# A change to a kernel

A Trainium2 kernel in raw Bass. Each change is traced through the code before it is run; then its result is given, and at the end why.

## The inputs

From the reference program:

~~~python
D_MODEL = 2048
BATCH = 1
SEQ = 256
DEPTH = 2
DEC_BATCH = 8
DEC_SEQ = 4
PAST_LEN = 2048
PAGE_SIZE = 128
HEAD_DIM = 128
H_A = 4
H_B = 4
H_C = 8
D_A = H_A * HEAD_DIM
D_B = H_B * HEAD_DIM
D_C = H_C * HEAD_DIM
D_MIX = D_A + D_B + D_C
D_FF = 4 * D_MODEL
CONV_W = 4
CHUNK = 64
ROPE_BASE = 10000.0
GATE_SOFTCAP = 15.0
NORM_EPS = 1e-6
IN_SPLITS = (D_A, D_A, D_A, D_A, H_A, H_A, D_B, D_B, D_B, D_B, D_C, D_C, D_C, D_C, H_C, H_C)
N_IN = 4 * D_A + 2 * H_A + 4 * D_B + 4 * D_C + 2 * H_C
kernel_name = 'hybrid_mlstm_retention_gdn_decoder_step'
_drawn_inputs = setup_inputs
def setup_inputs(seed: int = 0) -> dict:
    key = jax.random.key(seed)
    ks = jax.random.split(key, 24)
    f32 = jnp.float32
    nrm = lambda k, shape, s: jax.random.normal(k, shape, f32) * s
    gain = lambda k, n: 1.0 + 0.02 * jax.random.normal(k, (DEPTH, n), f32)
    dt = jnp.exp(jax.random.uniform(ks[20], (DEPTH, H_C), f32, math.log(1e-3), math.log(1e-1)))
    gate_bias = jnp.concatenate([
        -1.0 + 0.1 * jax.random.normal(ks[21], (DEPTH, H_A), f32),
        jnp.linspace(3.0, 6.0, H_A, dtype=f32)[None, :] + 0.1 * jax.random.normal(ks[22], (DEPTH, H_A), f32)], axis=-1)
    return {
        'x_prompt': nrm(ks[0], (BATCH, SEQ, D_MODEL), 1.0),
        'x_sample': nrm(ks[1], (DEC_BATCH, DEC_SEQ, D_MODEL), 1.0),
        'state_mlstm_C': nrm(ks[2], (DEPTH, DEC_BATCH, H_A, HEAD_DIM, HEAD_DIM), 0.3),
        'state_mlstm_n': nrm(ks[3], (DEPTH, DEC_BATCH, H_A, HEAD_DIM), 0.3),
        'state_mlstm_m': nrm(ks[4], (DEPTH, DEC_BATCH, H_A), 0.5),
        'state_ret_S': nrm(ks[5], (DEPTH, DEC_BATCH, H_B, HEAD_DIM, HEAD_DIM), 0.5),
        'state_gdn_S': nrm(ks[6], (DEPTH, DEC_BATCH, H_C, HEAD_DIM, HEAD_DIM), 0.1),
        'state_gdn_conv': nrm(ks[7], (DEPTH, DEC_BATCH, CONV_W - 1, 3 * D_C), 1.0),
        'norm_mix_pre': gain(ks[8], D_MODEL),
        'norm_mix_post': gain(ks[9], D_MODEL),
        'norm_mlp_pre': gain(ks[10], D_MODEL),
        'norm_mlp_post': gain(ks[11], D_MODEL),
        'w_in': nrm(ks[12], (DEPTH, D_MODEL, N_IN), D_MODEL ** -0.5),
        'mlstm_gate_bias': gate_bias,
        'gdn_conv_w': nrm(ks[13], (DEPTH, CONV_W, 3 * D_C), CONV_W ** -0.5),
        'gdn_A_log': jnp.log(jax.random.uniform(ks[14], (DEPTH, H_C), f32, 1.0, 16.0)),
        'gdn_dt_bias': dt + jnp.log(-jnp.expm1(-dt)),
        'norm_mlstm': gain(ks[15], D_A),
        'norm_ret': gain(ks[16], D_B),
        'norm_gdn': gain(ks[17], HEAD_DIM),
        'w_out': nrm(ks[18], (DEPTH, D_MIX, D_MODEL), D_MIX ** -0.5),
        'w_up': nrm(ks[19], (DEPTH, D_MODEL, D_FF), D_MODEL ** -0.5),
        'w_down': nrm(ks[23], (DEPTH, D_FF, D_MODEL), D_FF ** -0.5),
    }
def setup_inputs(seed=0):
    import zlib
    import numpy as np
    out = dict(_drawn_inputs(seed))
    spreads = {}
    factors = {'norm_mlp_pre': 2.786,
     'norm_mlp_post': 3.193,
     'norm_mlstm': 28.154,
     'norm_ret': 25.849,
     'norm_gdn': 20.699,
     'norm_mix_post': 2.853}
    for name, (base, spread) in spreads.items():
        noise = np.random.default_rng([zlib.crc32(name.encode()), seed]).standard_normal(out[name].shape)
        drawn = base * np.exp(spread * noise) if base else spread * noise
        out[name] = __import__('jax').numpy.asarray(drawn.astype(out[name].dtype))
    for name, factor in factors.items():
        out[name] = (out[name] * factor).astype(out[name].dtype)
    return out
~~~

## The kernel

This version passes the check below. Parts that the changes do not touch are left out, as marked.

~~~python
from contextlib import ExitStack
import numpy as np
import concourse.bass as bass
from concourse import mybir
F32 = mybir.dt.float32
F32R = mybir.dt.float32r
ACT = mybir.ActivationFunctionType
ALU = mybir.AluOpType
DEPTH = 2
D_MODEL = 2048
D_FF = 4 * D_MODEL
HD = 128
SEQ = 256
NB = 8
DS = 4
NS = NB * DS
T = SEQ + NS
TILES = ((0, 128, 128), (128, 256, 128), (256, 288, 32))
NC_ = D_MODEL // HD
H_C, H_B, H_A = 8, 4, 4
HEADS = H_C + H_B + H_A
SCALE = HD ** -0.5
# ... lines 23 to 29 left out
LEVELS = 5
# ... lines 31 to 35 left out
CO = CB_N - (CONVW - 1)
# ... lines 37 to 42 left out
ROOT_SLOT, INVERSE_SLOT, READ_SLOT = 5, 8, 10
# ... lines 44 to 50 left out
SIDE_BY_SIDE = [(t % 2, t // 2) for t in range(16)] + [divmod(t, 8) for t in range(16, SLOTS)]
JOINED = [(0, kk) for kk in range(7)] + [(1, kk) for kk in range(7)] + [(0, 7), (1, 7)] + [divmod(t, 8) for t in range(16, SLOTS)]
def shape_constants():
# ... lines 54 to 73 left out
    fold = (i[:, None] % NS == np.arange(NS)).astype(f)
# ... lines 75 to 105 left out
def build(nc, d):
    with ExitStack() as ctx:
        def sb(name, shape, dt=F32):
            return ctx.enter_context(nc.sbuf_tensor(name, shape, dt))
        sems = {}
        def sem(name):
            if name not in sems:
                sems[name] = ctx.enter_context(nc.semaphore(name))
            return sems[name]
        X = sb("X", [128, NC_, T])
# ... lines 116 to 124 left out
        ONES = sb("ONES", [128, HD])
        S, RS = sb("S", [128, T]), sb("RS", [128, T])
# ... lines 127 to 141 left out
        CUR = sb("CUR", [128, 3, 4])
# ... lines 143 to 152 left out
        XT = scratch([128, T])
# ... lines 154 to 156 left out
        TR = scratch([128, 4, HD])
# ... lines 158 to 161 left out
        DX = scratch([128, T])
        QK2 = scratch([128, 2, T])
        assert ybase[0] <= NC_ * T
        KS4, VS4 = XT[:, 0:HD], XT[:, HD:2 * HD]
        NX, NX_S = DX, Y[:].rearrange("p c t -> p (c t)")[:, dx_at + SEQ:dx_at + SEQ + HD]
        CB = sb("CB", [128, 3, CB_N])
        CB0 = CB[:, :, 0:CONVW - 1]
        AE = sb("AE", [128, 6, CO])
        ACC, EE = AE[:, 0:3], AE[:, 3:6]
        QKG = sb("QKG", [128, 2, T])
        AM = sb("AM", [128, T])
        SC = sb("SC", [128, 416])
        PMS = sb("PMS", [128, T + HD])
        PM, S1 = PMS[:, 0:T], PMS[:, T:T + HD]
        XM, XM_S = PM, PMS[:, SEQ:SEQ + HD]
        RHS = sb("RHS", [128, 2, HD])
        SMALLS = sb("SMALLS", [128, HD])
        SMALL = SMALLS[:, 0:2 * NS].rearrange("p (a b) -> p a b", b=NS)
        SQH, LG, GATE = [sb(n, [128, T]) for n in ("SQH", "LG", "GATE")]
        HHD, YY = AM, PM
        HHD_C, YY_C = QKG[:, 0], QKG[:, 1]
# ... lines 183 to 188 stand in the diff
        EXTI, EXTM = [a[0:H_A].rearrange("p a b -> p (a b)")[:, 0:EXT] for a in (COLA, COLB)]
        EXTF = AE[0:H_A, 2, 0:EXT]
        ROWB, ROWA, GU, CSUM = [yf[:, 1568 + j * T:1568 + (j + 1) * T] for j in range(4)]
        GT, IG, F0 = DX, QKG[:, 0], QKG[0:H_A, 1]
        MC, AR, EM = [cbf[0:H_A, CB_N * j + CONVW - 1:CB_N * j + CONVW - 1 + T] for j in range(3)]
        IR = AE[0:H_A, 5, 0:T]
        GWC = [c[:].rearrange("p a b -> p (a b)")[:, 0:NC_ // 2 * NS].rearrange("p (c m) -> p c m", m=NS) for c in (COLA, COLB)]
# ... lines 196 to 198 left out
        PABCD = ctx.enter_context(nc.psum_tensor("PABCD", [128, 4, 512], F32))
        PE_ = ctx.enter_context(nc.psum_tensor("PE_", [128, 512], F32))
        PF = ctx.enter_context(nc.psum_tensor("PF", [128, 512], F32))
        PA, PB, PC, PD = [PABCD[:, i] for i in range(4)]
# ... lines 203 to 245 left out
                    quad(base + 12 + 8 * q + j, "down_last", l, (q + 1, j))
                after_mlp(l)
        def two_at_once(kind, l):
            return kind == "up_first" or kind == "first" and l > 0
        def bank(kind, l, s):
# ... lines 251 to 258 stand in the diff
        def halves(a, lev):
            return a[:, 0:HD].rearrange("p (a g c) -> p a g c", a=2, c=FIRST_BLOCK * 2 ** lev)
        def read_number(kind, l, x):
            return l * (H_B + H_A - 1) + x[2] + (H_B if kind == "mls" else 0)
        def ul_before(l, kind, q):
# ... lines 264 to 284 left out
        def _(sp):
            def load(c, unit):
                k = slice(4 * c, 4 * c + 4)
                src = d["w"][unit, :, k] if isinstance(unit, int) else d["w"][bass.ds(unit, 1), :, k].rearrange("a p k m -> p (a k) m")
                sp.dma_start(RAW[c][:], src).then_inc(sem(f"raw_in{c}"), 16)
            for c in range(4):
                k = slice(4 * c, 4 * c + 4)
                sp.dma_start(X[:, k], d["x"][:, k]).then_inc(sem(f"x_in{c}"), 16)
# ... lines 293 to 314 left out
            for g in range(8):
                sp.wait_ge(sem("x_updated"), 2 * (16 * DEPTH + g + 1))
                k = slice(2 * g, 2 * g + 2)
                sp.dma_start(d["y"][:, k], X[:, k]).then_inc(sem("y_stored"), 16)
            sp.wait_ge(sem("y_stored"), 16 * 8)
        @block.gpsimd
        def _(pool):
# ... lines 322 to 333 left out
            def head(n, at, next_at, par):
# ... lines 335 to 342 left out
                pool.dma_start(one("sout", at)[:, HD:], CDEC.rearrange("p b e -> p (b e)")).then_inc(sem("state_out"), 16)
# ... lines 344 to 407 left out
        def _(pe):
            def mm(out, lhsT, rhs, start=True, stop=True):
                return nc.tensor.matmul(out, lhsT, rhs, start=start, stop=stop, skip_group_check=True)
            def turn(out, in_):
                return nc.tensor.transpose(out, in_, IDENT)
            def unit_part(Q, t, kind, l, x, joined):
                s, kk = JOINED[t] if joined else SIDE_BY_SIDE[t] if two_at_once(kind, l) else divmod(t, 8)
                hi, lo = (UH, UL) if kind in ("out", "down", "down0", "down_last") else (HH, HL)
                psum = bank(kind, l, s)[:, 0:T]
                if kk == 0 and not (two_at_once(kind, l) and s >= 2):
                    pe.wait_ge(sem("psum_read"), 4 * Q + s + 1)
                if kk % 2 == 0:
                    pe.wait_ge(sem("lo_ready"), 16 * Q + 4 * s + kk // 2 + 1)
                for k in (2 * kk, 2 * kk + 1):
# ... lines 422 to 429 left out
                    mm(psum, WH[s % 2][:, k], lo[:, k], False, False)
                    last = mm(psum, WL[s % 2][:, k], hi[:, k], False, k == NC_ - 1)
                if kk == 7:
                    last.then_inc(sem("unit_done"), 1)
                if joined and kk == 5 and s < 2:
# ... lines 435 to 457 stand in the diff
                mm(PC[:, 0:T], ONES[:], SQSUM, True, False)
                pe.wait_ge(sem("output_squares"), 2 * (NC_ * e + NC_ - 1) + 1)
                mm(PC[:, 0:T], ONES[:], SQ[:, 3], False, True).then_inc(sem("output_summed"), 1)
            def gate_part(t, kind, l):
                if kind != "first":
                    return
                group = divmod(t - 3, 4) if l else divmod(t - 9, 2)
                if group[1] == 0 and 0 <= group[0] < 4:
# ... lines 466 to 471 left out
                    for j in range(4):
                        i = mm(PD[NS * j:NS * j + NS, 0:T], GWC[k // 8][:, k % 8 + j], X[:, k + j], k == 0, k == NC_ - 4)
                    if k == NC_ - 4:
                        i.then_inc(gate("proj", 0)[0], 1)
                if t == 18:
                    pe.wait_ge(*gate("z", l))
                    pe.wait_ge(sem("constants_in"), 16 * len(con))
                    mm(PD[:, 0:T], con["c_apart"][:], GE).then_inc(gate("apart", 0)[0], 1)
            def gates(t, k, l, x):
                n, nk = x[0], x[1]
                if k == 1 and t == 0:
# ... lines 483 to 489 left out
                    for dst, src in ((PE_, ROWA), (PF, ROWB)):
                        for j in range(2):
                            turn(dst[:, j * HD:(j + 1) * HD], src[:, j * HD:(j + 1) * HD])
                    for dst, src in ((PE_, ROWA), (PF, ROWB)):
                        i = mm(dst[0:NS, SEQ:SEQ + HD], src[:, SEQ:T], IDENT)
# ... lines 495 to 498 left out
            def linear_head(step, kind, x, last):
# ... lines 500 to 502 left out
                q, k = (z[:, 0], z[:, 1]) if mls else (QK2[:, 0], QK2[:, 1])
# ... lines 504 to 506 left out
                if step == 0 and not mls:
                    pe.wait_ge(sem("z_ready"), 4 * n + 4)
                    pe.wait_ge(sem("state_ready"), n + 1)
                    mm(PC[:, 0:T], con["c_rot"][:], z[:, 0])
                    mm(PD[:, 0:T], con["c_rot"][:], z[:, 1]).then_inc(sem("ret_rotated"), 1)
                if step == 2:
# ... lines 513 to 519 left out
                    for dst, src, spread in ((PA, k, KS4), (PB, v, VS4)):
# ... lines 521 to 523 left out
                    last.then_inc(sem("kv_turned"), 1)
                    mm(PE_[:, 0:SEQ], k[:, 0:HD], q[:, 0:SEQ])
                    mm(PE_[:, SEQ:SEQ + HD], k[:, HD:SEQ], q[:, HD:SEQ])
                    mm(PE_[:, 384:416], KS4, q[:, SEQ:T]).then_inc(sem("scores"), 1)
                if step == 3:
# ... lines 529 to 541 left out
                    i = mm(PD[:, 0:HD], KW[:, 1], U_[:, 1], False, True)
                    if mls:
                        mm(PD[:, HD:HD + 1], KW[:, 0], ONES[:, 0:1], False, False)
                        mm(PD[:, HD:HD + 1], KW[:, 1], ONES[:, 0:1], False, True)
                        i = mm(PD[:, HD + 1:HD + 1 + NB], KW[:, 2], OWN[:], False, True)
                    i.then_inc(sem("prompt_state"), 1)
                if step == 4 and not mls:
                    pe.wait_ge(sem("ret_kept_out"), nk + 1)
                    mm(PC[:, 0:T], con["c_center"][:], YY).then_inc(sem("ret_centered"), 1)
# ... lines 551 to 559 left out
            def linear_read(kind, x):
# ... lines 561 to 564 left out
                for j in range(4):
                    two = SIN[:, 2 * j:2 * j + 2].rearrange("p b e -> p (b e)")
                    i = mm(PE_[NS * j:NS * j + NS, 0:2 * HD], SMALL[:, 0], two)
                i.then_inc(sem("state_read"), 1)
            def linear_read_direct(kind, x):
# ... lines 570 to 572 left out
                for b in range(NB):
                    c = slice(SEQ + DS * b, SEQ + DS * b + DS)
                    i = mm(PF[:, c], SIN[:, b], SMALL[:, 0, DS * b:DS * b + DS], b == 0, False)
                i.then_inc(sem("state_read"), 1)
            def linear_select(n):
                pe.wait_ge(sem("read_kept"), 2 * (n + 1))
                for j in range(2):
                    mm(PF[:, SEQ:T], RHS[:, j], con["c_fold"][:], j == 0, False)
            def head_sums(n):
                pe.wait_ge(sem("head_squares"), n + 1)
                pe.wait_ge(sem("state_kept"), n + 1)
                mm(PF[:, 0:T], ONES[:], SQH[:]).then_inc(sem("head_sums"), 1)
            def sample_state(n):
                pe.wait_ge(sem("values_spread"), n + 1)
                for r in range(4):
                    rows = slice(NS * r, NS * r + NS)
                    i = mm(PABCD[:, r, 0:2 * HD], KW[rows, 2], VEXP[rows].rearrange("p b e -> p (b e)"))
                i.then_inc(sem("sample_state"), 1)
            def gdn_front(t, x):
                n, nk, hk, par, pair = x
                for c, slot in ((0, 20), (1, 27)):
                    if t == slot:
# ... lines 595 to 597 left out
                        mm(PE_[:, 0:T], ONES[:], EE[:, c, 0:T]).then_inc(sem("gdn_sums"), 1)
            def gdn_head(t, x):
                n, nk, hk, par, pair = x
                v = Z[par][:, 2]
                if t == 2:
                    pe.wait_ge(sem("gdn_qk"), 2 * (nk + 1))
# ... lines 604 to 616 stand in the diff
                    pe.wait_ge(sem("gdn_v_spread"), nk + 1)
                    k = QK2[:, 1]
                    for dst, src, spread in ((PA, k, KS4), (PB, v, VS4)):
                        for j in range(2):
# ... lines 621 to 633 stand in the diff
                if t == ROOT_SLOT + 2:
                    pe.wait_ge(sem("gdn_root_sum"), nk + 1)
                    for j in range(2):
                        c = slice(j * HD, (j + 1) * HD)
                        mm(PE_[:, c], NX[:, c], Q2[:, c])
                    mm(PC[:, T:T + NS], NX_S, Q2[:, SEQ:T]).then_inc(sem("gdn_root_inverse"), 1)
                if INVERSE_SLOT <= t < INVERSE_SLOT + 2 * LEVELS:
                    lev, second = divmod(t - INVERSE_SLOT, 2)
                    R, TT = [TR[:, 0], TR[:, 1]], [TR[:, 2], TR[:, 3]]
                    if not second:
                        if lev == 0:
                            pe.wait_ge(sem("gdn_root_inverse_kept"), 2 * (nk + 1))
                        else:
                            pe.wait_ge(sem("gdn_inverse"), LEVELS * nk + lev)
# ... lines 648 to 656 stand in the diff
                        for j in range(2):
                            c = slice(j * (HD // 2), (j + 1) * (HD // 2))
                            i = mm(PE_[:, c], TT[j], PM[:, c])
                        i.then_inc(sem("gdn_TR"), 1)
                if t == 19:
# ... lines 662 to 667 stand in the diff
                        pe.wait_ge(sem("gdn_scores"), 2 * (nk + 1))
                        pe.wait_ge(sem("gdn_qkg"), 2 * (nk + 1))
                        pe.wait_ge(sem("state_in"), 16 * (n + 1))
                    out = PF[:, SEQ + DS * b:SEQ + DS * b + 2 * NS].rearrange("p (a c) -> p a c", c=NS)[:, :, 0:DS]
# ... lines 672 to 680 stand in the diff
                    pe.wait_ge(sem("gdn_rhs_s"), nk + 1)
                    mm(PC[:, HD:2 * HD], RS4, RHS[:, 1]).then_inc(sem("gdn_us"), 1)
                if t == 22:
                    pe.wait_ge(sem("gdn_s1_kept"), nk + 1)
                    mm(PB[:, HD:2 * HD], QKG[:, 1, HD:SEQ], S1).then_inc(sem("gdn_ks"), 1)
                if t == 24:
                    pe.wait_ge(sem("gdn_rhs"), nk + 1)
                    mm(PA[:, HD:2 * HD], TR[:, 1], RHS[:, 0]).then_inc(sem("gdn_u1"), 1)
                if t == 26:
# ... lines 690 to 692 left out
                    mm(PF[:, 0:HD], U_[:, 0], SC[:, 0:HD], False, False)
                    mm(PF[:, HD:SEQ], S1, QKG[:, 0, HD:SEQ], False, False)
                    mm(PF[:, HD:SEQ], U_[:, 1], SC[:, HD:SEQ], False, False)
                    pe.wait_ge(sem("sample_values"), n + 1)
                    mm(PF[:, SEQ:T], U_[:, 2], SC[:, SEQ:T], False, True).then_inc(sem("gdn_out"), 1)
# ... lines 698 to 735 left out
        def _(act):
            act.preload_act_table_set("natural_log_exp_and_others")
            def fn(out, in_, f=ACT.Copy, **kw):
                return nc.scalar.activation(out, in_, f, **kw)
# ... lines 740 to 751 left out
            def prenorm(l, e, gain, Q):
# ... lines 753 to 756 left out
                which = e // 2
                for g in range(NC_ // 2):
                    if e == 0 and l == 0 and g % 2 == 0:
                        hi_part(Q, g // 2)
                        act.wait_ge(sem(f"x_in{g // 2}"), 16)
                    for c in (2 * g, 2 * g + 1):
# ... lines 763 to 771 stand in the diff
                    hi_part(Q, 4)
                    norm_copy(0)
                    for piece in range(5, 8):
                        hi_part(Q, piece)
                    prenorm_scale(0)
            def norm_copy(e):
                act.wait_ge(sem("squares_summed"), (NC_ + 1) * e + NC_)
                fn(S[:], PC[:, 0:T]).then_inc(sem("s_ready_log"), 1)
            def prenorm_scale(e):
                act.wait_ge(sem("squares_summed"), (NC_ + 1) * (e + 1))
                fn(S[:], PC[:, 0:T], ACT.Ln, scale=1.0 / (NS * D_MODEL), bias=EPSC[:, 0:1]).then_inc(sem("s_ready_log"), 1)
                act.wait_ge(sem("s_ready_log"), 2 * (e + 1))
                fn(S[:], S[:], ACT.Exp, scale=-0.5).then_inc(sem("s_ready"), 1)
            def output_squares(t, kind, l, x):
# ... lines 786 to 795 left out
                fn(SQSUM if c == 0 else SQ[:, s], Y[:, c], ACT.Square).then_inc(sem("output_squares"), 1)
# ... lines 797 to 800 left out
            def norm_scale(count, dst, name):
                act.wait_ge(sem("output_summed"), count)
                fn(dst[:], PC[:, 0:T], ACT.Ln, scale=1.0 / D_MODEL, bias=EPSC[:, 0:1]).then_inc(sem(f"{name}_log"), 1)
# ... lines 804 to 833 left out
            def store_prompt_state(n, at):
                act.wait_ge(sem("state_kept"), n + 1)
                act.dma_start(d["sout"][bass.ds(at, 1), :, 0:HD].rearrange("a p e -> p (a e)"), SOUT[:]).then_inc(sem("prompt_out"), 16)
            def spread(out, a, name):
                fn(out.rearrange("p (r t) -> p r t", t=NS), a[:, SEQ:T].unsqueeze(1).to_broadcast([128, 4, NS])).then_inc(sem(name), 1)
            def decay_states(n, par, bc_count, some):
# ... lines 840 to 844 left out
                for b in some:
                    at = 2 * T + DS * b + DS - 1
# ... lines 847 to 858 left out
            def gate_log(n):
                act.wait_ge(sem("gate_sum"), n + 1)
                fn(LG[:], GATE[:], ACT.Ln).then_inc(sem("gate_log"), 1)
            def head_scale(n):
                act.wait_ge(sem("head_sums"), n + 1)
                fn(SQH[:], PF[:, 0:T], ACT.Ln, scale=1.0 / HD, bias=EPSC[:, 0:1]).then_inc(sem("head_log"), 1)
                act.wait_ge(sem("scale_log"), n + 1)
                fn(GATE[:], LG[:], ACT.Exp, scale=-1.0).then_inc(sem("head_scale"), 1)
            def linear_head(step, kind, l, x, last):
# ... lines 868 to 884 left out
                if step == 2:
                    act.wait_ge(sem("kv_turned"), n + 1)
# ... lines 887 to 899 left out
                if step == 3:
                    act.wait_ge(sem("prompt_state"), n + 1)
                    act.wait_ge(sem("prompt_out"), 16 * (n + 1))
                    fn(SOUT[:], PD[:, 0:HD]).then_inc(sem("state_kept"), 1)
# ... lines 904 to 906 left out
                if step == 5:
                    store_prompt_state(n, l * HEADS + (H_C + H_B if mls else H_C) + hk)
                    act.wait_ge(sem(f"{kind}_head"), nk + 1)
                    fn(SQH[:], HHD[:], ACT.Square).then_inc(sem("head_squares"), 1)
                if step == 8:
                    head_scale(n)
            def gdn_front(t, x):
                n, nk, hk, par, pair = x
                z = Z[par]
                for c in range(3):
# ... lines 917 to 934 left out
                    if t == first + 8 and c < 2:
                        act.wait_ge(sem("gdn_qkv"), 6 * nk + 2 * c + 2)
                        fn(EE[:, c, 0:T], z[:, c], ACT.Square).then_inc(sem("gdn_squares"), 1)
                for c, slot in ((0, 21), (1, 28)):
                    if t == slot:
                        act.wait_ge(sem("gdn_sums"), 2 * nk + c + 1)
                        fn(EE[:, c, 0:T], PE_[:, 0:T], ACT.Ln, bias=EPSC[:, 0:1]).then_inc(sem("gdn_l2_log"), 1)
                        act.wait_ge(sem("gdn_l2_log"), 2 * nk + c + 1)
                        fn(EE[:, c, 0:T], EE[:, c, 0:T], ACT.Exp, scale=-0.5).then_inc(sem("gdn_l2"), 1)
                if t == 30:
                    act.wait_ge(sem("gdn_qk"), 2 * (nk + 1))
                    spread(KS4, QK2[:, 1], "k_spread")
# ... lines 947 to 957 left out
            def gdn_head(t, l, x):
# ... lines 959 to 962 left out
                if t == 1:
# ... lines 964 to 966 left out
                    for j, (a, b, m) in enumerate(TILES):
                        fn(DX[:, a:b], bc[:, a:b], ACT.Relu, bias=CUR[:, j, 3:4]).then_inc(sem("gdn_dx"), 1)
                    act.wait_ge(sem("gdn_dx"), 6 * nk + 3)
                    fn(DX, DX, ACT.Exp, scale=-1.0).then_inc(sem("gdn_decay"), 1)
                    for j, (a, b, m) in enumerate(TILES):
                        fn(SC[:, a:b], bc[:, a:b], ACT.Relu, scale=-1.0, bias=CUR[:, j, 0:1]).then_inc(sem("gdn_dx"), 1)
                    act.wait_ge(sem("gdn_dx"), 6 * nk + 6)
                    fn(SC[:, 0:T], SC[:, 0:T], ACT.Exp, scale=-1.0).then_inc(sem("gdn_decay2"), 1)
                if t == 5:
                    act.wait_ge(sem("kv_turned"), n + 1)
                for j, (a, b, m) in enumerate(TILES):
# ... lines 978 to 993 stand in the diff
                if t == 9:
                    gate_log(n)
                if t == 18:
                    act.wait_ge(sem("state_read"), n + 1)
                    fn(SMALL[:, 0], PF[:, T:T + NS]).then_inc(sem("gdn_ks_kept"), 1)
# ... lines 999 to 1004 left out
                if t == 21:
                    act.wait_ge(sem("gdn_us"), nk + 1)
                    fn(U_[:, 2], PC[:, HD:2 * HD], scale=-1.0).then_inc(sem("sample_values"), 1)
# ... lines 1008 to 1014 left out
                if t == 27:
                    store_prompt_state(n, l * HEADS + hk)
                    act.wait_ge(sem("gdn_out"), nk + 1)
                    fn(HHD_C, PF[:, 0:T]).then_inc(sem("gdn_head"), 1)
                    fn(SQH[:], PF[:, 0:T], ACT.Square).then_inc(sem("head_squares"), 1)
                if t == 29:
                    head_scale(n)
            def mixer(t, kind, l, x, last=False, early=False):
                if kind == "gdn":
                    gdn_head(t, l, x)
                elif kind in ("ret", "mls"):
                    if not last and t == (EARLY_READ if early else LINEAR_READ)[1]:
                        act.wait_ge(sem("state_read"), x[0] + 1)
                        for j in range(2):
                            fn(RHS[:, j], PE_[:, j * HD:(j + 1) * HD], scale=PAIR[:, j:j + 1]).then_inc(sem("read_kept"), 1)
# ... lines 1030 to 1038 left out
            def quad(Q, kind, l, x, front=None, last_head=None, done=None):
                for t in range(SLOTS):
# ... lines 1041 to 1048 left out
                    if two_at_once(kind, l) and t in (8, 14):
# ... lines 1050 to 1053 left out
                    for s in (s,) if kind == "up" and c == 7 else {15: (0, 1), 23: (2,), 31: (3,)}.get(t, ()) if kind == "up_first" else ():
                        act.wait_ge(sem("up_relu"), up_units(l, x, s) + 1)
                        fn(UPT[s % 2], UPE[s % 2], ACT.Square).then_inc(sem("up_square"), 1)
# ... lines 1057 to 1080 left out
        def _(dve):
            tt, ts, stt = nc.vector.tensor_tensor, nc.vector.tensor_scalar, nc.vector.scalar_tensor_tensor
# ... lines 1083 to 1094 left out
            def prenorm_lo(l, which, gain, chunks=range(NC_)):
                for c in chunks:
                    dve.wait_ge(sem("hh_ready"), (2 * l + which) * NC_ + c + 1)
                    stt(HL[:, c], X[:, c], gain[:, c:c + 1], HH[:, c].bitcast(F32), ALU.mult, ALU.subtract)\
                        .then_inc(sem("hl_ready"), 1)
            def scale_y(l, which, g):
                e = 2 * l + which
                if g == 0:
                    dve.wait_ge(sem("rs_ready"), e + 1)
                    dve.wait_ge(sem("output_squares"), 2 * NC_ * (e + 1))
                    for c in range(2):
                        tt(Y[:, c], Y[:, c], RS[:], ALU.mult).then_inc(sem("y_scaled"), 1)
                        dve.wait_ge(sem("y_scaled"), 9 * e + c + 1)
                        tt(X[:, c], X[:, c], Y[:, c], ALU.add).then_inc(sem("x_updated"), 1)
# ... lines 1109 to 1222 left out
            def finish_log(n):
                dve.wait_ge(sem("head_log"), n + 2)
                dve.wait_ge(sem("gate_log"), n + 1)
                stt(LG[:], SQH[:], 0.5, LG[:], ALU.mult, ALU.add).then_inc(sem("scale_log"), 1)
            def finish_rest(n, par, silu):
                dve.wait_ge(sem("head_scale"), n + 1)
                stt(YY, HHD[:], AUX[par][:, AUX_GAIN:AUX_GAIN + 1], GATE[:], ALU.mult, ALU.mult).then_inc(sem("y_head"), 1)
# ... lines 1230 to 1249 left out
            def linear_head(step, kind, l, x):
# ... lines 1251 to 1253 left out
                if step == 0:
                    cap_gate(n)
                    dve.wait_ge(sem(f"aux_in{par}"), aux_count(kind, x))
                    if mls:
                        for j, r in ((0, 0), (1, 32)):
                            if j == 0:
                                dve.wait_ge(*gate("cols", l))
                            ts(CUR[:, :, j:j + 1], COLA[:, :, bass.ds(hk + r, 1)], 1.0, None, ALU.mult).then_inc(sem("mls_cur"), 1)
                if step == 1 and not mls:
# ... lines 1263 to 1268 left out
                    tt(QK2, ACC[:, 0:2, 0:T], EE[:, 0:2, 0:T], ALU.add).then_inc(sem("ret_qk"), 1)
                if step == 1 and mls:
# ... lines 1271 to 1273 left out
                    stt(LW[:, 0:HD], bc[:, 0:HD], CUR[:, 0, 0:1], never[:], ALU.add, ALU.add).then_inc(sem("mls_logw"), 1)
                    ts(LW[:, HD:SEQ], bc[:, HD:SEQ], CUR[:, 0, 0:1], None, ALU.add).then_inc(sem("mls_logw"), 1)
                    stt(LW[:, SEQ:384], bc[:, HD:SEQ], CUR[:, 1, 0:1], never[:], ALU.add, ALU.add).then_inc(sem("mls_logw"), 1)
                    stt(LW[:, 384:416], bc[:, SEQ:T], CUR[:, 2, 0:1], con["c_never_s"][:], ALU.add, ALU.add)\
                        .then_inc(sem("mls_logw"), 1)
                if step == 2:
                    q = z[:, 0] if mls else QK2[:, 0]
# ... lines 1281 to 1285 left out
                    if mls:
                        dve.wait_ge(sem("mls_w"), 2 * (nk + 1))
                        stt(SC[:, 0:384], PE_[:, 0:384], SCALE, LW[:, 0:384], ALU.mult, ALU.mult).then_inc(sem("mls_probs"), 1)
                        stt(SC[:, 384:416], PE_[:, 384:416], SCALE, LW[:, 384:416], ALU.mult, ALU.mult)\
# ... lines 1290 to 1294 left out
                    else:
                        dm = aux[:, AUX_STATE:AUX_STATE + T]
                        stt(SC[:, 0:SEQ], PE_[:, 0:SEQ], SCALE, dm[:, 0:SEQ], ALU.mult, ALU.mult).then_inc(sem("ret_probs"), 1)
                        stt(SC[:, SEQ:384], PE_[:, SEQ:384], SCALE, dm[:, 0:HD], ALU.mult, ALU.mult).then_inc(sem("ret_probs"), 1)
                        stt(SC[:, 384:416], PE_[:, 384:416], SCALE, dm[:, SEQ:T], ALU.mult, ALU.mult)\
                            .then_inc(sem("ret_probs"), 1)
                if step == 3:
                    dve.wait_ge(sem(f"{kind}_out"), nk + 1)
                    if mls:
                        stt(YY, PC[:, 0:T], -1.0, bc[:, T:2 * T], ALU.mult, ALU.max).then_inc(sem("mls_den"), 1)
                        dve.wait_ge(sem("mls_den"), 3 * nk + 1)
                        tt(YY, PC[:, 0:T], YY, ALU.max).then_inc(sem("mls_den"), 1)
# ... lines 1307 to 1309 left out
                        tt(HHD[:], PF[:, 0:T], YY, ALU.mult).then_inc(sem("mls_head"), 1)
# ... lines 1311 to 1316 left out
                        tt(NOUT[:, 1:], NOUT[:, 1:], PD[:, HD + 1:HD + 1 + NB], ALU.add).then_inc(sem("mls_nout"), 1)
                        nc.vector.tensor_copy(NOUT[:, 0:1], PD[:, HD:HD + 1]).then_inc(sem("mls_nout"), 1)
                    else:
                        nc.vector.tensor_copy(YY, PF[:, 0:T]).then_inc(sem("ret_kept_out"), 1)
                if step == 4 and not mls:
                    dve.wait_ge(sem("ret_centered"), nk + 1)
                    nc.vector.tensor_copy(HHD[:], PC[:, 0:T]).then_inc(sem("ret_head"), 1)
# ... lines 1324 to 1335 left out
            def gdn_head(t, l, x):
                n, nk, hk, par, pair = x
                bc = BC[par]
                if t == 7:
                    cap_gate(n)
                if t == 3:
# ... lines 1342 to 1348 stand in the diff
                    tt(NX, EYES[:], XM, ALU.subtract).then_inc(sem("gdn_root"), 1)
# ... lines 1350 to 1356 stand in the diff
                if t == 19:
                    dve.wait_ge(sem("gdn_scores"), 2 * (nk + 1))
                    sc = SC[:, 0:SEQ].rearrange("p (a b) -> p a b", a=2)
                    tt(sc, sc, con["c_causal"][:].unsqueeze(1).to_broadcast([128, 2, HD]), ALU.mult).then_inc(sem("gdn_probs"), 1)
                    tt(SC[:, SEQ:T], SC[:, SEQ:T], con["c_causal_s"][:], ALU.mult).then_inc(sem("gdn_probs"), 1)
                if INVERSE_SLOT <= t < INVERSE_SLOT + 2 * LEVELS:
# ... lines 1363 to 1368 stand in the diff
                        tt(halves(PM, lev), halves(PD, lev), m, ALU.mult).then_inc(sem("gdn_Pm"), 1)
                    else:
                        dve.wait_ge(sem("gdn_TR"), LEVELS * nk + lev + 1)
                        r = upper(TR[:, 0:2], lev)
                        if lev:
                            dve.wait_ge(sem("gdn_inverse"), LEVELS * nk + lev)
                        tt(r, r, halves(PE_, lev), ALU.subtract).then_inc(sem("gdn_inverse"), 1)
                if t == 8:
                    stt(QKG[:, 0], QK2[:, 0], SCALE, bc[:, T:2 * T], ALU.mult, ALU.mult).then_inc(sem("gdn_qkg"), 1)
                    tt(QKG[:, 1], QK2[:, 1], bc[:, T:2 * T], ALU.mult).then_inc(sem("gdn_qkg"), 1)
                if t == 19:
                    dve.wait_ge(sem("gdn_ks_turned"), nk + 1)
                    dve.wait_ge(sem("gdn_kept"), 6 * (nk + 1))
                    stt(RHS[:, 1], PC[:, 0:HD], CUR[:, 2, 1:2], V_[:, 2], ALU.mult, ALU.subtract).then_inc(sem("gdn_rhs_s"), 1)
                if t == 23:
                    dve.wait_ge(sem("gdn_ks"), nk + 1)
                    stt(RHS[:, 0], PB[:, HD:2 * HD], CUR[:, 1, 1:2], V_[:, 1], ALU.mult, ALU.subtract).then_inc(sem("gdn_rhs"), 1)
                if t == 26:
# ... lines 1387 to 1389 left out
                    stt(SOUT[:], S1, bc[:, T + SEQ - 1:T + SEQ], PB[:, 2 * HD:3 * HD], ALU.mult, ALU.add).then_inc(sem("state_kept"), 1)
# ... lines 1391 to 1394 left out
            def gdn_tail(l, x):
                n, nk, hk, par, pair = x
                dve.wait_ge(sem("head_scale"), n + 1)
                stt(YY_C, HHD_C, AUX[par][:, AUX_GAIN:AUX_GAIN + 1], GATE[:], ALU.mult, ALU.mult).then_inc(sem("y_head"), 1)
# ... lines 1399 to 1405 left out
            def gdn_front(t, l, x):
                n, nk, hk, par, pair = x
                aux, z = AUX[par], Z[par]
                for c in range(3):
                    first = CONV_SLOTS[c]
                    taps = TAPS_A_SLOT[c]
                    if first < t <= first + CONVW // taps:
                        if t == first + 1:
                            dve.wait_ge(sem("gdn_conv_in"), 9 * nk + 3 * c + 3)
                        for w in range(taps * (t - first - 1), taps * (t - first)):
# ... lines 1416 to 1418 left out
                            else:
                                dve.wait_ge(sem("gdn_taps"), 12 * nk + 4 * c + w)
                                stt(ACC[:, c], CB[:, c, w:w + CO], tap, ACC[:, c], ALU.mult, ALU.add).then_inc(sem("gdn_taps"), 1)
# ... lines 1422 to 1429 left out
                if t == 31:
                    dve.wait_ge(*gate("cols", l))
                    for j, (src, r, sign) in enumerate(((COLA, 64, 1.0), (COLA, 96, 1.0), (COLB, 64, 1.0), (COLA, 64, -1.0))):
                        ts(CUR[:, :, j:j + 1], src[:, :, bass.ds(hk + r, 1)], sign, None, ALU.mult).then_inc(sem("gdn_cur"), 1)
                for c, slot in ((0, 23), (1, 29)):
                    if t == slot:
                        dve.wait_ge(sem("gdn_l2"), 2 * nk + c + 1)
                        tt(QK2[:, c], z[:, c], EE[:, c, 0:T], ALU.mult).then_inc(sem("gdn_qk"), 1)
# ... lines 1438 to 1440 left out
            def evac(Q, s, kind, l, x):
# ... lines 1442 to 1452 left out
                elif kind in ("up", "up_first"):
# ... lines 1454 to 1456 left out
                    stt(UPE[s % 2], psum, 0.0, S[:], ALU.max, ALU.mult).then_inc(sem("up_relu"), 1)
# ... lines 1458 to 1474 left out
            def add_square(kind, l, x, s):
# ... lines 1476 to 1482 left out
                tt(SQSUM, SQSUM, SQ[:, (s - 1) % 4], ALU.add).then_inc(sem("squares_added"), 1)
# ... lines 1484 to 1666 left out
~~~

## The check

Each version is built for the chip and then run in the instruction-level simulator with its race detector on. The run must end, and the outputs must be finite and agree with the reference within bounds. A version can fail by a data race, a semaphore race, a deadlock, NaN or inf, wrong values, a read of memory that it has not written, or a refusal by the build. The simulator fills memory that was never written with NaN and refuses most reads of bytes that still belong to an earlier tile. The race detector takes semaphore waits and drains, with what follows from them, as order. Queue order serves between TensorE's matmuls and transposes, except in the row-tile case below; on another engine it does not order a compute instruction's write after an earlier compute instruction's read, whatever the distance. It also counts as data races, when nothing orders them, two engines on one PSUM bank and 32-partition quadrant, reads included; two matmuls from different row tiles of one tiling mode into one bank and quadrant; and two Pool instructions in which different Q7 cores both read or both write the same 16 partitions, the cores being counted from each operand's start partition. A wait on an engine's compute instruction covers its earlier compute instructions. Most reads of SBUF or PSUM bytes last written under another tensor's name are refused, padding included.

## Change 1, to the kernel above

~~~diff
--- before.py
+++ after.py
@@ -183,6 +183,7 @@
         LW = EE.rearrange("p a b -> p (a b)")[:, 0:416]
         SQ = AE[:].rearrange("p a b -> p (a b)")[:, 0:4 * T].rearrange("p (a b) -> p a b", b=T)
         SQSUM = AE[:].rearrange("p a b -> p (a b)")[:, 4 * T:5 * T]
+        SQN = [AE[:].rearrange("p a b -> p (a b)")[:, j * T:(j + 1) * T] for j in range(6)] + [SQH[:], LG[:]]
         GW = [SIN[:], Z[1][:].rearrange("p a t -> p (a t)")[:, 0:NC_ // 2 * HD].rearrange("p (c m) -> p c m", m=HD)]
         yf, cbf = [u[:].rearrange("p c t -> p (c t)") for u in (Y, CB)]
         ZG, GE, RESETS = [yf[:, j * T:(j + 1) * T] for j in range(3)]
@@ -251,8 +252,8 @@
             return (PE_, PF)[s - 2] if two_at_once(kind, l) and s >= 2 else PU[s % 2]
         def chunks_at(t, kind, l):
             if two_at_once(kind, l):
-                return (t, t + 1) if 0 <= t < 16 and t % 2 == 0 else ()
-            return (2 * t, 2 * t + 1) if t < 8 else ()
+                return range(t - 2, t + 2) if t < 16 and t % 4 == 2 else ()
+            return range(2 * t - 2, 2 * t + 2) if t < 8 and t % 2 == 1 else ()
         def upper(a, lev):
             b = FIRST_BLOCK * 2 ** lev
             return a.rearrange("p a (g c) -> p a g c", c=2 * b)[:, :, :, b:2 * b]
@@ -435,23 +436,21 @@
                     last.then_inc(sem("three_quarters_done"), 1)
             def turn_of(k):
                 return H_B + k if k < H_C else k - H_C if k < H_C + H_B else k
-            def norm_sum(e, c):
-                j = c % 4
-                pe.wait_ge(sem("squares"), NC_ * e + c + 1)
-                mm(PC[NS * j:NS * j + NS, 0:T], ONES[:, 0:NS], SQ[:, j], c < 4, c >= NC_ - 4).then_inc(sem("squares_summed"), 1)
+            def norm_sums(e, chunks):
+                if not chunks:
+                    return
+                pe.wait_ge(sem("squares"), NC_ * e + chunks[-1] + 1)
+                for j, c in enumerate(chunks):
+                    i = mm(PC[NS * j:NS * j + NS, 0:T], ONES[:, 0:NS], SQN[c % 8], c < 4, c >= NC_ - 4)
+                i.then_inc(sem("squares_summed"), 4)
             def norm_fold(e):
                 pe.wait_ge(sem("s_ready_log"), 2 * e + 1)
                 mm(PC[:, 0:T], ONES[:], S[:]).then_inc(sem("squares_summed"), 1)
             def norm_part(t, kind, l, x):
                 if kind in ("first", "up_first"):
                     e = 2 * l + (1 if kind == "up_first" else 0)
-                    if two_at_once(kind, l):
-                        at, fold = (t if 1 < t < 16 else t - 1 if t == 1 else -1), 17
-                    else:
-                        at, fold = t, 9
-                    for c in chunks_at(at, kind, l):
-                        norm_sum(e, c)
-                    if t == fold:
+                    norm_sums(e, chunks_at(t, kind, l))
+                    if t == (17 if two_at_once(kind, l) else 9):
                         norm_fold(e)
             def output_sum(e):
                 pe.wait_ge(sem("squares_added"), (NC_ - 2) * (e + 1) + 1)
@@ -604,13 +603,12 @@
                     pe.wait_ge(sem("k_spread"), n + 1)
                     pe.wait_ge(sem("state_ready"), n + 1)
                     q, k = QK2[:, 0], QK2[:, 1]
-                    stationary = (k[:, 0:HD], k[:, HD:SEQ], KS4)
-                    for (a, b, m), kt in zip(TILES, stationary):
-                        i = mm(PC[:, a:b], kt, k[:, a:b])
-                    i.then_inc(sem("gdn_kk"), 1)
+                    for a, b, m in TILES[0:2]:
+                        mm(PC[:, a:b], k[:, a:b], k[:, a:b])
+                    mm(PC[:, SEQ:T + NS].rearrange("p (a c) -> p a c", a=2), KS4, QK2[:, :, SEQ:T]).then_inc(sem("gdn_kk"), 1)
                     pe.wait_ge(sem("head_log"), n + 1)
-                    for (a, b, m), kt in zip(TILES, stationary):
-                        i = mm(PF[:, a:b], kt, q[:, a:b])
+                    for a, b, m in TILES[0:2]:
+                        i = mm(PF[:, a:b], k[:, a:b], q[:, a:b])
                     i.then_inc(sem("scores"), 1)
                 if t == 4:
                     pe.wait_ge(sem("gdn_qkv"), 6 * (nk + 1))
@@ -621,13 +619,9 @@
                             turn(dst[:, j * HD:(j + 1) * HD], src[:, j * HD:(j + 1) * HD])
                         last = turn(dst[:, SEQ:SEQ + HD], spread)
                     last.then_inc(sem("kv_turned"), 1)
-                if t == ROOT_SLOT:
+                if t == ROOT_SLOT + 1:
                     pe.wait_ge(sem("gdn_root"), 2 * (nk + 1))
-                    for j, src in enumerate((XM[:, 0:HD], XM[:, HD:SEQ], XM_S)):
-                        i = turn(PD[:, j * HD:(j + 1) * HD], src)
-                    i.then_inc(sem("gdn_root_turned"), 1)
-                if t == ROOT_SLOT + 1:
-                    pe.wait_ge(sem("gdn_root_kept"), nk + 1)
+                    pe.wait_ge(sem("gdn_root_turned"), nk + 1)
                     for (a, b, m), xt in zip(TILES, (XM[:, 0:HD], XM[:, HD:SEQ], XM_S)):
                         i = mm(PD[:, a:b], xt, XT[:, a:b])
                     i.then_inc(sem("gdn_root_square"), 1)
@@ -648,9 +642,10 @@
                         for j in range(2):
                             i = mm(halves(PD, lev)[:, j], AM[:, j * HD:(j + 1) * HD], upper(TR[:, 0:2], lev)[:, j])
                         i.then_inc(sem("gdn_P"), 1)
-                        for j in range(2):
-                            i = turn(PE_[:, SEQ + j * HD:SEQ + (j + 1) * HD], R[j])
-                        i.then_inc(sem("gdn_turned"), 1)
+                        if lev == LEVELS - 1:
+                            for j in range(2):
+                                i = turn(PE_[:, SEQ + j * HD:SEQ + (j + 1) * HD], R[j])
+                            i.then_inc(sem("gdn_turned"), 1)
                     else:
                         pe.wait_ge(sem("gdn_Pm"), LEVELS * nk + lev + 1)
                         pe.wait_ge(sem("gdn_turned_kept"), LEVELS * nk + lev + 1)
@@ -662,6 +657,8 @@
                     pe.wait_ge(sem("gdn_inverse"), LEVELS * (nk + 1))
                     pe.wait_ge(sem("gdn_kept"), 6 * (nk + 1))
                     mm(PA[:, 0:HD], TR[:, 0], V_[:, 0]).then_inc(sem("gdn_u0"), 1)
+                    pe.wait_ge(sem("gdn_ks_kept"), nk + 1)
+                    turn(PC[:, 0:HD], SMALLS[:]).then_inc(sem("gdn_ks_turned"), 1)
                 if READ_SLOT <= t < READ_SLOT + NB:
                     b = t - READ_SLOT
                     if b == 0:
@@ -672,9 +669,6 @@
                     i = mm(out, SIN[:, b], QKG[:, :, SEQ + DS * b:SEQ + DS * b + DS], b == 0, False)
                     if b == NB - 1:
                         i.then_inc(sem("state_read"), 1)
-                if t == 18:
-                    pe.wait_ge(sem("gdn_ks_kept"), nk + 1)
-                    turn(PC[:, 0:HD], SMALLS[:]).then_inc(sem("gdn_ks_turned"), 1)
                 if t == 20:
                     pe.wait_ge(sem("gdn_u0_kept"), nk + 1)
                     mm(PB[:, 0:HD], KW[:, 0], U_[:, 0]).then_inc(sem("gdn_s1"), 1)
@@ -763,9 +757,9 @@
                         act.wait_ge(sem("x_updated"), 2 * (16 * l + 4 * e + g) + (c + 1 if g == 0 else 2))
                         fn(HH[:, c], X[:, c], scale=gain[:, c:c + 1]).then_inc(sem("hh_ready"), 1)
                     for c in (2 * g, 2 * g + 1):
-                        if c >= 4:
-                            act.wait_ge(sem("squares_summed"), (NC_ + 1) * (2 * l + which) + c - 3)
-                        fn(SQ[:, c % 4], X[:, c], ACT.Square).then_inc(sem("squares"), 1)
+                        if c >= 8:
+                            act.wait_ge(sem("squares_summed"), (NC_ + 1) * (2 * l + which) + c // 4 * 4 - 4)
+                        fn(SQN[c % 8], X[:, c], ACT.Square).then_inc(sem("squares"), 1)
                     if (e or l) and g in (0, 1, 3, 5):
                         hi_part(Q, (g + 1) // 2 + 4)
                 if e == 0 and l == 0:
@@ -978,16 +972,13 @@
                     if t == 5 + j:
                         fn(KW[:, j], PA[:, j * HD:(j + 1) * HD], scale=CUR[:, j, 2:3]).then_inc(sem("gdn_kept"), 1)
                         fn(V_[:, j], PB[:, j * HD:(j + 1) * HD], scale=CUR[:, j, 1:2]).then_inc(sem("gdn_kept"), 1)
-                if t == ROOT_SLOT:
-                    act.wait_ge(sem("gdn_root_turned"), nk + 1)
-                    fn(XT, PD[:, 0:T]).then_inc(sem("gdn_root_kept"), 1)
                 if t == ROOT_SLOT + 2:
                     act.wait_ge(sem("gdn_root_inverse"), nk + 1)
                     fn(TR[:, 0:2].rearrange("p a b -> p (a b)"), PE_[:, 0:SEQ]).then_inc(sem("gdn_root_inverse_kept"), 1)
                     fn(RS4.rearrange("p (r t) -> p r t", t=NS), PC[:, T:T + NS].unsqueeze(1).to_broadcast([128, 4, NS]))\
                         .then_inc(sem("gdn_root_inverse_kept"), 1)
-                if INVERSE_SLOT <= t < INVERSE_SLOT + 2 * LEVELS and (t - INVERSE_SLOT) % 2 == 0:
-                    act.wait_ge(sem("gdn_turned"), LEVELS * nk + (t - INVERSE_SLOT) // 2 + 1)
+                if t == INVERSE_SLOT + 2 * LEVELS - 2:
+                    act.wait_ge(sem("gdn_turned"), nk + 1)
                     fn(TR[:, 2:4].rearrange("p a b -> p (a b)"), PE_[:, SEQ:2 * SEQ]).then_inc(sem("gdn_turned_kept"), 1)
                 if t == 6:
                     gate_exp(n, par)
@@ -1342,7 +1333,8 @@
                     dve.wait_ge(sem("gdn_kk"), nk + 1)
                     dve.wait_ge(sem("gdn_decay"), nk + 1)
                     for j, (a, b, m) in enumerate(TILES):
-                        stt(AM[:, a:b], PC[:, a:b], CUR[:, j, 1:2], DX[:, a:b], ALU.mult, ALU.mult).then_inc(sem("gdn_A"), 1)
+                        kk = PC[:, T:T + NS] if j == 2 else PC[:, a:b]
+                        stt(AM[:, a:b], kk, CUR[:, j, 1:2], DX[:, a:b], ALU.mult, ALU.mult).then_inc(sem("gdn_A"), 1)
                     dve.wait_ge(sem("gdn_A"), 3 * (nk + 1))
                     tt(XM, AM[:], FOURS[:], ALU.mult).then_inc(sem("gdn_root"), 1)
                     dve.wait_ge(sem("gdn_root"), 2 * nk + 1)
@@ -1350,7 +1342,11 @@
                     dve.wait_ge(sem("scores"), n + 1)
                     dve.wait_ge(sem("gdn_decay2"), nk + 1)
                     stt(SC[:, 0:SEQ], PF[:, 0:SEQ], SCALE, SC[:, 0:SEQ], ALU.mult, ALU.mult).then_inc(sem("gdn_scores"), 1)
-                    stt(SC[:, SEQ:T], PF[:, SEQ:T], SCALE, SC[:, SEQ:T], ALU.mult, ALU.mult).then_inc(sem("gdn_scores"), 1)
+                    stt(SC[:, SEQ:T], PC[:, SEQ:T], SCALE, SC[:, SEQ:T], ALU.mult, ALU.mult).then_inc(sem("gdn_scores"), 1)
+                if t == ROOT_SLOT:
+                    dve.wait_ge(sem("kv_turned"), n + 1)
+                    dve.wait_ge(sem("gdn_root"), 2 * nk + 1)
+                    nc.vector.transpose(XT, XM).then_inc(sem("gdn_root_turned"), 1)
                 if t == ROOT_SLOT + 1:
                     dve.wait_ge(sem("gdn_root_square"), nk + 1)
                     tt(Q2, PD[:, 0:T], EYES[:], ALU.add).then_inc(sem("gdn_root_sum"), 1)
@@ -1363,6 +1359,13 @@
                     lev, second = divmod(t - INVERSE_SLOT, 2)
                     mask = con["c_levels"]
                     if not second:
+                        if lev < LEVELS - 1:
+                            R, TT = [TR[:, 2 * j:2 * j + 2].rearrange("p a b -> p (a b)") for j in range(2)]
+                            if lev == 0:
+                                dve.wait_ge(sem("gdn_root_inverse_kept"), 2 * nk + 1)
+                            else:
+                                dve.wait_ge(sem("gdn_inverse"), LEVELS * nk + lev)
+                            nc.vector.transpose(TT, R).then_inc(sem("gdn_turned_kept"), 1)
                         dve.wait_ge(sem("gdn_P"), LEVELS * nk + lev + 1)
                         b = FIRST_BLOCK * 2 ** lev
                         m = upper(mask[:, lev:lev + 1], lev).to_broadcast([128, 2, HD // (2 * b), b])
~~~

### Trace

1. The diff in order.
- `SQN`: eight square buffers, six T-wide pieces of `AE` plus `SQH` and `LG`.
- `chunks_at`: four chunks per call, at other slots.
- `norm_sums`/`norm_part`: one wait and one increment of 4 per four matmuls into PC.
- PE t==2: the sample k·k and q·k products become one matmul into PC 256:320.
- PE ROOT_SLOT: the turns of `XM` through PD go.
- PE inverse: turns only at the last level.
- PE ks turn: moved from t==18 to t==19.
- ACT prenorm: `SQN`, with waits from c>=8.
- ACT: the `XT` copy goes; the `TR[:, 2:4]` copy runs only at slot 18.
- DVE: AM and SC read the new PC columns; `XT` and `TT` come from `nc.vector.transpose`.

2. Chunk schedule. With two at once, t=2,6,10,14 give `range(t - 2, t + 2)` = 0-3, 4-7, 8-11, 12-15. Otherwise t=1,3,5,7 give the same groups. In each, `j` equals c%4, so starts (c<4) and stops (c>=12) fall as before, one per 32-row quadrant. Other callers of `chunks_at`, if any, are left out.

3. Counts. Four increments of 4 make 16, and the fold makes 17 per e, so `(NC_ + 1) * e + NC_` in `norm_copy` and `(NC_ + 1) * (e + 1)` still match. ACT at c=8..11 waits 17e+4, meaning chunks 0-3 are read and `SQN[0..3]` are free; at c=12..15 it waits 17e+8, freeing `SQN[4..7]`. Both close.

4. Does the coarser exchange deadlock? With two at once, PE at t=2 needs squares of c=3, which ACT makes at g=1 with no PE wait. ACT at g=4 needs PE t=2; before that PE uses k up to 3 and weight piece 4 of the second unit, made at g=0. ACT at g=6 needs PE t=6; by then HH is made through chunk 11 and pieces 4-7 by g=5. At l=0, g=4 needs PE t=1 and g=6 needs t=3, whose k 6,7 and piece 1 exist by g=3. No cycle in the printed lines.

5. Is an increment of 4 on a matmul allowed? The Trainium skill's overview lists compute semaphores as incrementing by 1 and DMA ones by 16. Every other compute increment printed is 1. Whether the builder refuses 4 is not shown by any line; it stays an open risk, not a finding.

6. `SQN` lifetimes. 6T fits in `AE`: each of its rows is CO long, and `EE[:, c, 0:T]` needs CO >= T. `SQSUM` and `SQ[:, 3]` are read by PE before `output_summed`, which leads through `rs_ready` and `scale_y` to `x_updated`, which ACT awaits before the squares. `LG` and `SQH` of the last head are consumed before `y_head`, hence before `x_updated`. Later writers (`IR`, `EE`, `gate_log`) appear to need S or z, made after the fold, itself behind all sums on PE. Startup writes to `SQH` or `LG`, if any, are left out.

7. Sample products. `QK2[:, :, SEQ:T]` is [128,2,32], q first; the output is PC 256:288 for q and 288:320 for k. DVE reads `PC[:, T:T + NS]` for AM (k) and `PC[:, SEQ:T]` for SC (q): the halves agree. 64 columns lie inside one bank. A start here clears bits, not the data of columns 0:256.

8. Could PE overwrite PC 256:320 early, or touch the bank during DVE's SC read? The next write is `mm(PC[:, T:T + NS], NX_S, ...)` at t=7, behind `gdn_root_sum`, which DVE signals at t=6 after its t==3 reads; the check lets that wait cover earlier ones. The previous head's ACT read of PC 288:320 was awaited through `gdn_root_inverse_kept`. PF's sample columns start afresh at READ_SLOT, where b==0 starts and clears the bank's bits. Closed.

9. `XT` by DVE. The Trainium skill's Vector page says this transpose makes independent 32×32 blocks, not a full 128×128. Is that enough? `XM` is AM masked by `FOURS`, four-wide diagonal blocks by the root scheme, so prompt blocks off the 32×32 diagonal are zero. 288 columns are nine blocks, 128 rows four.

10. Sample block: the old XT rows 32 and up held turned `S1` columns, since `XM_S` runs past `XM`. The old result could be right only if `XM`'s sample rows from 32 up are zero (by the mask or beta), because those rows met `XM[p,m]` in the sum. Then the new rows are zeros and rows 0:32 hold the true transpose. The definition of `FOURS` is left out, but both forms need the same property.

11. Hazards on `XT`. It shares bytes with `KS4`/`VS4`; PE reads them at t=2 and t=4, and DVE waits `kv_turned` n+1, which covers both. `gdn_root` 2nk+1 covers `XM`. PE waits `gdn_root_turned` nk+1 before squaring. The next `spread` into `KS4` is on ACT, which had waited `gdn_root_inverse`, later on PE than the square. `PM` is next written after `gdn_root_square`. Ordered. No printed wait on `gdn_root_kept` remains.

12. Levels. Five doublings to 128 imply a first block of 4, so R's blocks are 4, 8, 16, 32 at lev 0..3: all inside 32×32 diagonal blocks. At lev 4 blocks are 64 wide, and PE does the full turn. `if lev < LEVELS - 1` splits exactly there. In the new lines `R` is `TR[:, 0:2]` flat and `TT` is `TR[:, 2:4]` flat; each half has its own diagonal, so in-place block transposition fits.

13. Hazards on `TT`. At lev 1..3 PE's earlier `TT` read is behind `gdn_TR`, awaited by DVE before its update. At lev 0 the previous head's ACT write reached PE's read through `gdn_turned_kept`, then `gdn_TR`. R at lev 0 is written before `gdn_root_inverse_kept` 2nk+1, ACT's first of two increments in order. DVE's in-place write of R follows its transpose read through `gdn_turned_kept`, PE, `gdn_TR`. ACT's write at lev 4 follows PE's lev 3 read through `gdn_turned`.

14. Is `gdn_turned_kept` racy with two incrementing engines? Per head DVE gives 5nk+1..5nk+4; ACT gives 5nk+5 only after `gdn_turned`, which PE raises after `gdn_inverse` 5nk+4, after DVE's four. The next head's DVE increment follows ACT's `gdn_root_inverse_kept`, later on ACT. Ordered. `gdn_turned` is nk+1 on both sides.

15. The moved ks turn. PE at t=19 waits `gdn_inverse` 5(nk+1), then `gdn_ks_kept` from ACT t=18. DVE's inverse block at t=19 stands before its `gdn_ks_turned` wait, so DVE is not stuck first. PC 0:128 was last read by DVE at t=3. No cycle.

16. Weighing. No certain fault appears. The riskiest new access is DVE's write of `XT` over `KS4`/`VS4`, closed by `dve.wait_ge(sem("kv_turned"), n + 1)`; the block transpose is closed by `if lev < LEVELS - 1`. Residual risk lies in the increment of 4 and in left-out users of `LG`, `SQH` and `chunks_at`. The forecast is a pass.

Verdict before the run: it passes the check (chance of passing: 77 in 100).

### Result

The version passed the check. It also gave the right result on a Trainium2 chip.

## Why change 1 passed

A near version failed with a data race:

~~~text
PsumBankConflict: PSUM bank conflict (core 0): DVE READ(PE_) and the earlier Activation READ(PE_) both use PSUM bank 6, partitions 0-31, and nothing orders them: the earlier instruction is Activation instruction #281 and engine DVE is only synchronized with Activation instructions through #278.
Prior Instruction I-18709 : ACT Activation wait:S[gdn_root_inverse]>=1 out=[dt.float32@Y_set+2048:[[4608, 128], [1, 256]]] in=[dt.float32@PE__set:[[512, 128], [1, 256]], 0, 1, 0] func=ActivationFunctionType.Copy  update:S[gdn_root_inverse_kept]++1
[cut]
~~~

From that version to this one:

~~~diff
--- before.py
+++ after.py
@@ -1363,6 +1363,5 @@
                             R, TT = [TR[:, 2 * j:2 * j + 2].rearrange("p a b -> p (a b)") for j in range(2)]
                             if lev == 0:
-                                dve.wait_ge(sem("gdn_root_inverse"), nk + 1)
-                                R = PE_[:, 0:SEQ]
+                                dve.wait_ge(sem("gdn_root_inverse_kept"), 2 * nk + 1)
                             else:
                                 dve.wait_ge(sem("gdn_inverse"), LEVELS * nk + lev)
~~~

The easiest place to break was the level 0 transpose, where DVE now takes over work that PE and ACT did. At `INVERSE_SLOT`, ACT has copied the root inverse from `PE_[:, 0:SEQ]` into `TR[:, 0:2]`, and DVE then transposes it. The line that keeps it right is `dve.wait_ge(sem("gdn_root_inverse_kept"), 2 * nk + 1)`: the first increment of that semaphore in a head is the one on ACT's copy, so DVE starts after ACT has left the bank, and it reads `TR` in SBUF.

The near version waited `gdn_root_inverse` and set `R = PE_[:, 0:SEQ]`. That wait ordered DVE after PE only. The message names DVE READ(PE_) against ACT's Copy I-18709, which waits `S[gdn_root_inverse]>=1` and updates `gdn_root_inverse_kept`: two engines were released by one matmul onto bank 6, partitions 0-31. The rule, in the check and on the Trainium skill's PSUM page, is that two engines may not use one bank and quadrant unordered, two reads included.

The block transposes hold because DVE turns 32×32 blocks, and `if lev < LEVELS - 1` leaves the last level to PE; the simulator and the chip run agree.

The trace in hindsight. The forecast was right. Step 13 decided it: "R at lev 0 is written before `gdn_root_inverse_kept` 2nk+1, ACT's first of two increments in order" is the order the near version lacked. It treated it as a data order on `TR` and did not mention the bank conflict that reading `PE_` would bring. Steps 9, 10 and 12 carried the 32×32 risk and rested on the left-out `FOURS`, mask and `FIRST_BLOCK` lines, and the right values on both runs settle that doubt. Step 5's open question is settled: the build takes an increment of 4 on a matmul, and the chip run gave the right result. The doubts of steps 2 and 6 about left-out users of `chunks_at`, `LG` and `SQH` showed no fault. Two slot numbers in the trace are false: with `INVERSE_SLOT` 8 and `LEVELS` 5 the inverse block runs at slots 8 to 17, so step 1's `TR[:, 2:4]` copy runs at slot 16, not 18, and step 15's "DVE's inverse block at t=19" does not exist. Step 15's conclusion still holds, since DVE's last inverse step, at t=17, comes before its `gdn_ks_turned` wait at t=19.

To carry over. When a vector transpose replaces a TensorE turn, check that the wait covers the engine that copies the source out of PSUM, since two unordered reads of one bank and quadrant conflict, and that the nonzero data stays inside 32×32 diagonal blocks.
